# A change to a kernel

A Trainium2 kernel in raw Bass for eight cores. Each change is traced through the code before it is run; then its result is given, and at the end why.

## The inputs

From the reference program:

~~~python
D_MODEL = 1024
BATCH = 8
SEQ = 4096
DEPTH = 1
HEAD_DIM = 64
MIX_WIDTH = D_MODEL
ATTN_WIDTH = 3 * MIX_WIDTH // 4
N_ATTN_HEADS = ATTN_WIDTH // HEAD_DIM
CONV_WIDTH = MIX_WIDTH - ATTN_WIDTH
CONV_KERNEL = 31
DILATION_PATTERNS = ((128, 1), (512, 4), (2048, 16))
ROPE_DIM = HEAD_DIM // 4
ROPE_THETA = 500000.0
D_FF = 2816
FFN_CONV_KERNEL = 3
IN_PROJ_WIDTH = 3 * ATTN_WIDTH + 2 * CONV_WIDTH
DEEPNORM_ALPHA = (2.0 * DEPTH) ** 0.25
DEEPNORM_BETA = (8.0 * DEPTH) ** -0.25
LN_EPS = 1e-5
def setup_inputs(seed: int = 0) -> dict:
    key = jax.random.key(seed)
    ks = jax.random.split(key, 20)
    f32 = jnp.float32
    def nrm(k, shape, scale):
        return jax.random.normal(k, shape, f32) * scale
    x = jax.random.normal(ks[0], (BATCH, SEQ, D_MODEL), f32)
    positions = jnp.broadcast_to(jnp.arange(SEQ, dtype=jnp.int32)[None, :], (BATCH, SEQ))
    return {
        "x": x,
        "positions": positions,
        "w_in": nrm(ks[1], (DEPTH, D_MODEL, IN_PROJ_WIDTH), D_MODEL ** -0.5),
        "b_glu": nrm(ks[2], (DEPTH, 2 * CONV_WIDTH), 0.02),
        "conv_w": nrm(ks[3], (DEPTH, CONV_KERNEL, CONV_WIDTH), CONV_KERNEL ** -0.5),
        "conv_b": nrm(ks[4], (DEPTH, CONV_WIDTH), 0.02),
        "conv_ln_g": 1.0 + nrm(ks[5], (DEPTH, CONV_WIDTH), 0.02),
        "conv_ln_b": nrm(ks[6], (DEPTH, CONV_WIDTH), 0.02),
        "w_out": nrm(ks[7], (DEPTH, MIX_WIDTH, D_MODEL), DEEPNORM_BETA * MIX_WIDTH ** -0.5),
        "ln1_g": 1.0 + nrm(ks[8], (DEPTH, D_MODEL), 0.02),
        "ln1_b": nrm(ks[9], (DEPTH, D_MODEL), 0.02),
        "w_ffn_in": nrm(ks[10], (DEPTH, D_MODEL, 2 * D_FF), D_MODEL ** -0.5),
        "ffn_conv_w": nrm(ks[11], (DEPTH, FFN_CONV_KERNEL, D_FF), FFN_CONV_KERNEL ** -0.5),
        "ffn_conv_b": nrm(ks[12], (DEPTH, D_FF), 0.02),
        "w_ffn_out": nrm(ks[13], (DEPTH, D_FF, D_MODEL), DEEPNORM_BETA * D_FF ** -0.5),
        "ln2_g": 1.0 + nrm(ks[14], (DEPTH, D_MODEL), 0.02),
        "ln2_b": nrm(ks[15], (DEPTH, D_MODEL), 0.02),
    }
~~~

## The kernel

This version passes the check below. Parts that the changes do not touch are left out, as marked.

~~~python
import contextlib
import numpy as np
import concourse.bass as bass
import concourse.mybir as mybir
from concourse.bass_utils import run_bass_kernel_spmd
F32 = mybir.dt.float32
BF16 = mybir.dt.bfloat16
I32 = mybir.dt.int32
ALU = mybir.AluOpType
AF = mybir.ActivationFunctionType
S = 4096
D = 1024
NT = S // 128
IPW = 2816
DFF = 2816
NFC = DFF // 128
ALPHA = float(2.0 ** 0.25)
EPS = 1e-5
PI = float(np.pi)
INVF = [float(v) for v in np.power(np.float32(500000.0), -np.arange(8, dtype=np.float32) / np.float32(8)).astype(np.float32)]
PPW = 160
def AP(t, off, dims):
    return bass.AP(t, off, [list(d) for d in dims])
def attention_steps():
    steps = []
    for hp in range(6):
# ... lines 27 to 39 left out
PREFILL = 6
RATE = 1.17
def fused_schedule(steps):
# ... lines 43 to 45 left out
        for T in range(32 * p, 32 * p + 32):
# ... lines 47 to 49 left out
        atoms.append(("TT", 32 * p + 31))
    for tg in range(8):
        atoms += [("CV", (2 * tg + cc, part)) for cc in range(2) for part in range(4)] + [("CM", tg), ("CQ", tg)]
    seq = [("ldhp", 0), ("ldv16", 0)] + [("ldv", (0, i)) for i in range(4)]
    said = set()
    later = []
    turns = []
    wait_phase = []
    def say(ev):
        seq.append(ev)
        said.add(ev)
    def may(a):
        kind, x = a
        if kind in ("QK", "VV", "TT", "CM", "CQ") or x[1] == 0:
# ... lines 64 to 75 left out
        kind, x = a
# ... lines 77 to 84 left out
        if kind in ("QK", "VV", "TT"):
# ... lines 86 to 98 left out
                          [5, ("c5", 2 * x + 1)], [5, ("c6", 2 * x)], [6, ("c6", 2 * x + 1)]])
    def due():
        for it in later:
            it[0] -= 1
        for it in [it for it in later if it[0] <= 0]:
            later.remove(it)
            say(it[1])
        for p, ev in list(wait_phase):
            if p == 0 or ("qst", 8 * p + 7) in said:
                wait_phase.remove((p, ev))
                say(ev)
    credit = 0.0
    for _ in range(PREFILL * 2):
        due()
        for _ in range(2):
            if atoms and atoms[0][1] < 32 + PREFILL and may(atoms[0]):
                emit(atoms.pop(0))
    K = len(steps)
    wfi = 0
    say(("S", 0))
    for k in range(K + 3):
# ... lines 120 to 124 left out
        if 0 <= v < K and steps[v]["kind"] != 16:
            say(("V", v))
            s = steps[v]
            if s["kind"] == 4:
# ... lines 129 to 131 left out
                if s["h2"]:
                    later.append([2, ("ms", u // 2)])
                    nx = s["hp"] + 1
                    if nx < 6:
                        if s["w"] == 1:
                            wait_phase += [(nx // 2, ("ldhp", nx)), (nx // 2, ("ldv16", nx))]
                        for i in range(4):
                            if s["w"] == min(2 * i + 2, 7):
                                wait_phase.append((nx // 2, ("ldv", (nx, i))))
        due()
        if k % 6 == 5 and wfi < 44:
# ... lines 143 to 161 left out
    def out_tile(j):
        return [("A", (j, 0)), ("E", ("A", j, 0)), ("A", (j, 1)), ("E", ("A", j, 1))]
    for s in range(8):
        if s < 5:
            sch += out_tile(s) + [("S", ("A", s))]
# ... lines 167 to 197 left out
def build():
    nc = bass.Bass("TRN2", target_bir_lowering=False)
    def dram(name, shape, dt, kind):
        return nc.dram_tensor(name, shape, dt, kind=kind)
# ... lines 202 to 210 left out
    QTd = dram("QTd", [6, 128, S], BF16, "Internal")
    KTd = dram("KTd", [6, 128, S], BF16, "Internal")
    Vd = dram("Vd", [6, S, 192], BF16, "Internal")
# ... lines 214 to 218 left out
    NK = len(steps)
    seq = fused_schedule(steps)
    sched = mlp_schedule()
    with contextlib.ExitStack() as st:
        def sb(stack, name, shape, dt):
            return stack.enter_context(nc.sbuf_tensor(name, shape, dt))
        def sem(name):
            return st.enter_context(nc.semaphore(name))
        def sems(name, n):
            return [sem("%s%d" % (name, i)) for i in range(n)]
        ps = st.enter_context(nc.psum_tensor("ps", [128, 4096], F32))
        psb = ps.bitcast(BF16)
        def bank(b, n=512):
            return ps[:, b * 512: b * 512 + n]
        def bank16(b, n):
            return psb[:, b * 1024: b * 1024 + n]
# ... lines 235 to 238 left out
        mbase = sb(st, "s_mbase", [128, 256], BF16)
        m1 = sb(st, "s_m1", [128, 1024], BF16)
        m4 = sb(st, "s_m4", [128, 1024], BF16)
# ... lines 242 to 244 left out
        with contextlib.ExitStack() as su:
# ... lines 246 to 257 left out
            winf = sb(su, "p_winf", [128, 8, 768], BF16)
            xs = [sb(su, "p_xs%d" % i, [128, 8, 128], BF16) for i in range(4)]
            qk = [sb(su, "p_qk%d" % i, [128, 512], BF16) for i in range(2)]
            vt = [sb(su, "p_vt%d" % i, [128, 2, 192], BF16) for i in range(2)]
            qs = [sb(su, "p_qs%d" % i, [128, 4, 512], BF16) for i in range(2)]
            ra = [sb(su, "p_ra%d" % i, [128, 8, 16], F32) for i in range(2)]
            rb = [sb(su, "p_rb%d" % i, [128, 8, 16], F32) for i in range(2)]
# ... lines 265 to 274 left out
                xb = [sb(sa, "a_xb%d" % i, [128, D], BF16) for i in range(2)]
                xT = [sb(sa, "a_xT%d" % i, [128, 4, 8, 128], BF16) for i in range(2)]
                sgt = [sb(sa, "a_sg%d" % i, [128, 512], F32) for i in range(2)]
            qt = [sb(su, "c_qt%d" % i, [128, S], BF16) for i in range(2)]
            kt = [sb(su, "c_kt%d" % i, [128, S], BF16) for i in range(2)]
            v1 = sb(su, "c_v1", [128, 32, 192], BF16)
            v4 = sb(su, "c_v4", [128, 8, 4, 192], BF16)
# ... lines 282 to 303 left out
        l_pp, l_bc, l_pos = sem("l_pp"), sem("l_bc"), sem("l_pos")
        l_win, l_winc, l_wf = sems("l_win", 8), sems("l_winc", 8), sems("l_wf", 8)
        l_wout, l_wfo = sems("l_wout", 8), sems("l_wfo", 8)
        l_xf, l_xst, l_xs, l_vst, l_qst = sems("l_xf", 4), sems("l_xst", 2), sems("l_xs", 4), sems("l_vst", 2), sems("l_qst", 2)
        l_cost = sems("l_cost", 2)
        l_q, l_k, l_mst = sems("l_q", 2), sems("l_k", 2), sems("l_mst", 2)
        l_v1, l_v4, l_v16 = sems("l_v1_", 4), sems("l_v4_", 4), sems("l_v16_", 2)
        l_wfis = sems("l_wfis", 4)
        l_mx, l_xr, l_x1r, l_yst = sems("l_mx", 3), sems("l_xr", 2), sems("l_x1r", 2), sems("l_yst", 4)
        l_wb = sems("l_wb", 3)
        c_pool, c_mask, c_dg, c_rope, c_sin = [sem("c_" + n) for n in ("pool", "mask", "dg", "rope", "sin")]
# ... lines 315 to 317 left out
        b_cv, b_cva, b_sq, b_mean, b_msq, b_m2 = [sem("b_" + n) for n in ("cv", "cva", "sq", "mean", "msq", "m2")]
        b_var, b_rstd, b_n1, b_nx, b_e, b_co = [sem("b_" + n) for n in ("var", "rstd", "n1", "nx", "e", "co")]
        t_S, t_exp, t_mkP, t_mkD, t_pv = [sem("t_" + n) for n in ("S", "exp", "mkP", "mkD", "pv")]
        t_ln, t_rden, t_fin = [sem("t_" + n) for n in ("ln", "rden", "fin")]
        d_mf, d_ev, d_ssq, d_st, d_n, d_x1b, d_xh = [sem("d_" + n) for n in ("mf", "ev", "ssq", "st", "n", "x1b", "xh")]
        d_st0 = sem("d_st0")
        d_hg, d_hu, d_e2, d_e3, d_e4, d_e5, d_e6 = [sem("d_" + n) for n in ("hg", "hu", "e2", "e3", "e4", "e5", "e6")]
        N_POOLC = 17
        on_pool = [k % 3 == 0 for k in range(NK)]
        mkP_no, mkD_no, pv_no, ring_no = [], [], [], []
        nP = nD = nV = 0
# ... lines 329 to 338 left out
        index = {}
# ... lines 340 to 342 left out
        for T in range(32):
# ... lines 344 to 355 left out
        for kind, j in sched:
# ... lines 357 to 360 left out
        def ring_bank(r):
            return 6 + r % 2
# ... lines 363 to 404 left out
        def pe_vv(e, T):
            wait_turn(e, ("VV", T))
            for dc in range(8):
                i = e.matmul(bank(turn_bank[("VV", T)], 256), lhsT=xT[T // 4 % 2][:, T % 4, dc, :] if T < 32 else xs[T % 4][:, dc, :],
                             rhs=(win0 if T < 32 else winf)[:, dc, 512:768], start=(dc == 0), stop=(dc == 7))
            i.then_inc(a_pj, 1)
        def pe_tt(e, T):
            wait_turn(e, ("TT", T))
            e.wait_ge(a_rot, T + 1)
            for c in range(4):
                i = e.transpose(out=bank16(turn_bank[("TT", T)], 512)[:, c * 128:(c + 1) * 128],
                                in_=qk[T % 2][:, c * 128:(c + 1) * 128], identity=ident[:])
            i.then_inc(a_qktr, 1)
        def pe_front(e):
            def xtr(T):
                e.wait_ge(a_cast, T + 1)
                if T >= 2:
                    e.wait_ge(a_xev, T - 1)
                for dc in range(8):
                    i = e.transpose(out=bank16(3 + T % 2, 1024)[:, dc * 128:(dc + 1) * 128], in_=xb[T % 2][:, dc * 128:(dc + 1) * 128],
                                    identity=ident[:])
                i.then_inc(a_xtr, 1)
# ... lines 427 to 455 left out
        def wait_front(e):
            e.wait_ge(a_cvv, 16)
            e.wait_ge(a_sig, 16)
            e.wait_ge(a_u, 16)
            e.wait_ge(a_qkev, 32)
            for s_ in l_xst:
                e.wait_ge(s_, 16 * 4)
        def pe_fused(e):
            e.wait_ge(a_sig, 16)
            e.wait_ge(a_u, 16)
            for kind, x in seq:
                if kind == "S":
                    s = steps[x]
                    hp, lo, d = s["hp"], s["h2"] * 64, s["kind"]
                    if x == 0:
                        wait_front(e)
                    if x == index[(16, hp, 0, 0)]:
                        e.wait_ge(l_q[hp % 2], 16 * (hp // 2 + 1))
                        e.wait_ge(l_k[hp % 2], 16 * (hp // 2 + 1))
                    if x >= 2:
                        e.wait_ge(t_exp, x - 1)
                    o = (x % 2) * 1024
                    for (r, t, qlo, qhi, col) in s["pieces"]:
                        i = e.matmul(ps[:, o + col: o + col + qhi - qlo],
                                     lhsT=AP(kt[hp % 2], lo * S + r + d * 128 * t, [[S, 64], [d, 128]]),
                                     rhs=AP(qt[hp % 2], lo * S + r + d * qlo, [[S, 64], [d, qhi - qlo]]), start=True, stop=True)
                    i.then_inc(t_S, 1)
                elif kind == "V":
                    s = steps[x]
# ... lines 485 to 500 left out
                    if d == 1:
                        if u >= 2:
                            e.wait_ge(t_fin, u - 1)
                        for n, (r, t, qlo, qhi, col) in enumerate(s["pieces"]):
                            i = e.matmul(ps[:, o + qlo - 512 * w: o + qhi - 512 * w], lhsT=v1[:, t, vsl], rhs=p[:, col: col + qhi - qlo],
                                         start=(n == 0), stop=True, skip_group_check=True)
                        if w == 0:
                            last = index[(16, hp, h2, 7)]
                            e.wait_ge(t_mkP, mkP_no[last])
# ... lines 510 to 512 left out
                        for r in range(16):
                            for t in range(2):
                                if 2 * t <= w <= 5 + 2 * t:
                                    c = r * 384 + 192 * t + 32 * w - 64 * t
                                    i = e.matmul(AP(ps, o + r, [[4096, 128], [16, 32]]), lhsT=v16[hp % 2][:, t, r, vsl],
                                                 rhs=pt16[h2][:, c: c + 32], start=False, stop=True, skip_group_check=True)
                    else:
                        for (r, t, qlo, qhi, col) in s["pieces"]:
                            i = e.matmul(AP(ps, o + r + 4 * (qlo - 128 * w), [[4096, 128], [4, qhi - qlo]]), lhsT=v4[:, t, r, vsl],
                                         rhs=p[:, col: col + qhi - qlo], start=False, stop=True, skip_group_check=True)
                    i.then_inc(t_pv, 1)
                elif kind == "QK":
# ... lines 525 to 553 left out
        def wait_fused(e):
            e.wait_ge(t_pv, nV)
            e.wait_ge(t_fin, 96)
            e.wait_ge(t_mkP, nP)
            e.wait_ge(t_mkD, nD)
            e.wait_ge(b_msq, 8)
            e.wait_ge(b_co, 16)
            for s_ in l_mst:
                e.wait_ge(s_, 16 * 24)
            for s_ in l_cost:
                e.wait_ge(s_, 16 * 8)
# ... lines 565 to 619 left out
        def act_qk(e, T):
            e.wait_ge(a_pj, 2 * T + 1)
            if T >= 2:
                e.wait_ge(a_qktr, T - 1)
            e.activation(out=qk[T % 2][:], in_=bank(turn_bank[("QK", T)]), func=AF.Copy).then_inc(a_cp, 1)
        def act_front(e):
            def cast(T):
                e.wait_ge(l_xf[T % 4], 16 * (T // 4 + 1))
                if T >= 2:
                    e.wait_ge(a_xtr, T - 1)
                e.activation(out=xb[T % 2][:], in_=xf[T % 4][:], func=AF.Copy).then_inc(a_cast, 1)
# ... lines 631 to 648 left out
        def chunk_of(k):
            s = steps[k]
            o = (k % 2) * 1024
            if s["kind"] == 16:
                p = pt16[s["h2"]][:, s["rp"] * 768: s["rp"] * 768 + 768].rearrange("p (a b) -> p a b", b=384)
                return AP(ps, o, [[4096, 128], [512, 2], [1, 384]]), p, m16[:].rearrange("p (a b) -> p a b", b=384)
            p = pt[ring_no[k] % 4]
            first, last = s["w"] == 0, s["w"] == 7
            if s["kind"] == 1:
                a, b = (64 if first else 0), (960 if last else 1024)
                return ps[:, o + a: o + b], p[:, a:b], m1[:, a:b]
            a, b = (64 if first else 0), (192 if last else 256)
            return (AP(ps, o + a, [[4096, 128], [256, 4], [1, b - a]]), p[:].rearrange("p (r c) -> p r c", c=256)[:, :, a:b],
                    m4[:].rearrange("p (r c) -> p r c", c=256)[:, :, a:b])
        def act_fused(e):
            for kind, x in seq:
# ... lines 665 to 673 left out
                elif kind == "L":
                    hp, w, h2 = x // 16, x // 2 % 8, x % 2
                    num, den = (slice(0, 64), slice(64, 128)) if h2 == 0 else (slice(64, 128), slice(0, 64))
                    r_ = rd[x // 2 % 2]
                    e.wait_ge(t_pv, pv_no[index[(4, hp, h2, w)]])
                    if x >= 4:
                        e.wait_ge(t_fin, x - 3)
                    e.activation(out=r_[num, :], in_=bank(4 + x % 2)[den, :], func=AF.Ln).then_inc(t_ln, 1)
                    e.wait_ge(t_ln, x + 1)
                    e.activation(out=r_[num, :], in_=r_[num, :], func=AF.Exp, scale=-1.0).then_inc(t_rden, 1)
                elif kind == "qk":
                    act_qk(e, x)
                elif kind == "cv":
                    tg, cc = divmod(x, 2)
                    e.wait_ge(b_cv, x + 1)
                    if x == 0:
                        e.wait_ge(a_qkev, 96)
                        for s_ in l_vst:
                            e.wait_ge(s_, 16 * 48)
                        for s_ in l_qst:
                            e.wait_ge(s_, 32 * 12)
                    if x >= 4:
                        e.wait_ge(b_n1, x - 3)
# ... lines 697 to 721 left out
            def silu(n):
                e.wait_ge(d_e4, n + 1)
                if n >= 2:
                    e.wait_ge(d_e6, n - 1)
                e.activation(out=ss[n % 2][:], in_=tt_[n % 3][:].rearrange("p a b -> p (a b)"), func=AF.Silu).then_inc(d_e5, 1)
# ... lines 727 to 753 left out
        def ln_ev(j):
            return ring[("A" if j[0] == "A" else "O", (j[1], 1))]
        def dve_rope(e):
            n = 0
            def step(i):
                i.then_inc(c_rope, 1)
# ... lines 760 to 796 left out
        ROPE_TO_SIN = 9 + NT + 11
        def dve_rot(e, T):
            tt, o = T % 32, turn_bank[("QK", T)] * 512
            a, b = ra[T % 2], rb[T % 2]
            def pv3(lo, n):
                return AP(ps, o + lo, [[4096, 128], [64, 8], [1, n]])
            def csb(off, n):
                return AP(cs, tt * 32 + off, [[NT * 32, 128], [0, 8], [1, n]])
            e.wait_ge(a_cp, T + 1)
            if T >= 2:
                e.wait_ge(a_rot, T - 1)
            e.tensor_tensor(out=a[:], in0=pv3(0, 16), in1=csb(0, 16), op=ALU.mult)
            e.tensor_tensor(out=b[:, :, 0:8], in0=pv3(8, 8), in1=csb(16, 8), op=ALU.mult)
            e.tensor_tensor(out=b[:, :, 8:16], in0=pv3(0, 8), in1=csb(24, 8), op=ALU.mult).then_inc(a_rp, 1)
            e.wait_ge(a_rp, T + 1)
            e.tensor_tensor(out=AP(qk[T % 2], 0, [[512, 128], [64, 8], [1, 16]]), in0=a[:], in1=b[:], op=ALU.add).then_inc(a_rot, 1)
        def dve_vv(e, T):
            e.wait_ge(a_pj, 2 * T + 2)
            if T >= 2:
                e.wait_ge(l_vst[T % 2], 16 * (T // 2))
            e.tensor_copy(out=AP(vt[T % 2], 0, [[384, 128], [192, 2], [128, 2], [1, 64]]),
                          in_=bank(turn_bank[("VV", T)], 256).rearrange("p (a b c) -> p a b c", b=2, c=64)).then_inc(a_vev, 1)
        def dve_tt(e, T):
            g = T // 4
            e.wait_ge(a_qktr, T + 1)
            if T % 4 == 0 and g >= 2:
                e.wait_ge(l_qst[g % 2], 32 * (g // 2))
            e.tensor_copy(out=qs[g % 2][:, :, (T % 4) * 128:(T % 4 + 1) * 128],
                          in_=bank16(turn_bank[("TT", T)], 512).rearrange("p (c t) -> p c t", t=128)).then_inc(a_qkev, 1)
        def dve_front(e):
            def xev(T):
                g = T // 4
                e.wait_ge(a_xtr, T + 1)
                if T % 4 == 0 and g >= 2:
                    e.wait_ge(a_cvv, 2 * (g - 1))
                    e.wait_ge(l_xst[g % 2], 16 * (g // 2))
                e.tensor_copy(out=xT[g % 2][:, T % 4].rearrange("p c t -> p (c t)"), in_=bank16(3 + T % 2, 1024)).then_inc(a_xev, 1)
# ... lines 834 to 836 left out
            for T in range(32):
# ... lines 838 to 845 left out
                if T % 4 == 3:
                    g = T // 4
                    for cc in range(2):
# ... lines 849 to 851 left out
                        e.scalar_tensor_tensor(out=uTb[:, cc, 16 + g * 512: 16 + (g + 1) * 512], in0=bank(7), scalar=pp[:, 68 + cc:69 + cc],
                                               in1=sgt[n % 2][:], op0=ALU.add, op1=ALU.mult).then_inc(a_u, 1)
            dve_tt(e, 31)
        def dve_fused(e):
            e.wait_ge(c_mask, 16)
            for kind, x in seq:
                if kind == "X" and not on_pool[x]:
                    _, p, m = chunk_of(x)
                    e.wait_ge(t_exp, x + 1)
                    e.tensor_tensor(out=p, in0=p, in1=m, op=ALU.mult).then_inc(t_mkD, 1)
                elif kind == "M":
                    num = slice(0, 64) if x % 2 == 0 else slice(64, 128)
                    e.wait_ge(t_rden, x + 1)
                    if x >= 4:
                        e.wait_ge(l_mst[x // 2 % 2], 16 * (x // 4))
                    e.tensor_tensor(out=ms[x // 2 % 2][num, :], in0=bank(4 + x % 2)[num, :], in1=rd[x // 2 % 2][num, :],
                                    op=ALU.mult).then_inc(t_fin, 1)
                elif kind == "qk":
                    dve_rot(e, x)
                elif kind == "vv":
                    dve_vv(e, x)
                elif kind == "tt":
                    dve_tt(e, x)
                elif kind == "c2":
                    e.wait_ge(b_msq, x + 1)
                    e.wait_ge(b_m2, x + 1)
                    if x:
                        e.wait_ge(b_nx, 6 * x)
                    e.tensor_tensor(out=rstd[:], in0=bank(turn_bank[("CQ", x)]), in1=m2[:], op=ALU.subtract).then_inc(b_var, 1)
                    for cc in range(2):
                        e.tensor_tensor(out=cn[cc][:], in0=cva[(2 * x + cc) % 4][:], in1=bank(turn_bank[("CM", x)]),
                                        op=ALU.subtract).then_inc(b_n1, 1)
                elif kind == "c4":
                    tg, cc = divmod(x, 2)
                    e.wait_ge(b_rstd, 2 * tg + 2)
                    e.wait_ge(b_n1, x + 1)
                    e.tensor_tensor(out=cn[cc][:], in0=cn[cc][:], in1=rstd[:], op=ALU.mult).then_inc(b_nx, 1)
                    e.wait_ge(b_nx, 3 * x + 1)
                    if x >= 2:
                        e.wait_ge(b_co, x - 1)
                    e.tensor_scalar(out=cx[cc][:], in0=cn[cc][:], scalar1=pp[:, 64 + cc:65 + cc], scalar2=pp[:, 66 + cc:67 + cc],
                                    op0=ALU.mult, op1=ALU.add).then_inc(b_nx, 1)
                    e.wait_ge(b_nx, 3 * x + 2)
                    e.tensor_scalar_max(out=ce[cc][:], in0=cx[cc][:], scalar1=-60.0).then_inc(b_nx, 1)
                elif kind == "c6":
                    e.wait_ge(b_e, 3 * x + 3)
                    if x >= 2:
                        e.wait_ge(l_cost[x % 2], 16 * (x // 2))
                    e.tensor_tensor(out=co[x % 2][:], in0=cx[x % 2][:], in1=ce[x % 2][:], op=ALU.mult).then_inc(b_co, 1)
# ... lines 901 to 903 left out
            def gated(n):
                e.wait_ge(d_e5, n + 1)
                e.wait_ge(d_hu, n + 1)
                e.tensor_tensor(out=aT[:, n % NFC, :], in0=bank(4 + n % 2), in1=ss[n % 2][:], op=ALU.mult).then_inc(d_e6, 1)
# ... lines 908 to 959 left out
        def load_win(e, dst, p, sems_):
            for dc in range(8):
                src = win_d.ap()[dc * 128:(dc + 1) * 128, 0:2304].rearrange("p (a b c) -> p a b c", a=3, b=3)[:, :, p, :]
                e.dma_start(out=dst[:, dc, 0:768].rearrange("p (a c) -> p a c", a=3), in_=src).then_inc(sems_[dc], 16)
        def pool_front(e):
            e.memset(ident[:], 0.0).then_inc(c_pool, 1)
            e.wait_ge(c_pool, 1)
            e.affine_select(out=ident[:], in_=ident[:], compare_op=ALU.not_equal, fill=1.0, base=0, pattern=[[-1, 128]],
                            channel_multiplier=1).then_inc(c_pool, 1)
            load_win(e, win0, 0, l_win)
            for t in vt:
                e.memset(t[:], 1.0).then_inc(c_pool, 1)
            for dc in range(8):
                e.dma_start(out=win0[:, dc, 768:1280], in_=win_d.ap()[dc * 128:(dc + 1) * 128, 2304:2816]).then_inc(l_winc[dc], 16)
            e.memset(uTb[:], 0.0).then_inc(c_pool, 1)
            e.memset(onesf[:], 1.0 / 256.0).then_inc(c_pool, 1)
            e.memset(epsT[:], EPS).then_inc(c_pool, 1)
            e.memset(oneT[:], 1.0).then_inc(c_pool, 1)
            e.memset(mbase[:], 1.0).then_inc(c_pool, 1)
            e.wait_ge(c_pool, 9)
            e.affine_select(out=mbase[:], in_=mbase[:], compare_op=ALU.is_ge, fill=0.0, base=0, pattern=[[1, 256]],
                            channel_multiplier=-1).then_inc(c_pool, 1)
            e.wait_ge(c_pool, 10)
            e.affine_select(out=mbase[:], in_=mbase[:], compare_op=ALU.is_ge, fill=0.0, base=128, pattern=[[-1, 256]],
                            channel_multiplier=1).then_inc(c_pool, 1)
            e.wait_ge(c_pool, 11)
            col = 0
            for (j0, n) in ((192, 64), (64, 192), (0, 256), (0, 256), (0, 192), (0, 64)):
                e.tensor_copy(out=m1[:, col:col + n], in_=mbase[:, j0:j0 + n]).then_inc(c_pool, 1)
                col += n
            for (c0, j0, n) in ((0, 192, 64), (64, 64, 128), (192, 0, 64)):
                for r in range(4):
                    e.tensor_copy(out=m4[:, 256 * r + c0: 256 * r + c0 + n], in_=mbase[:, j0:j0 + n]).then_inc(c_mask, 1)
            for r in range(2):
                e.tensor_copy(out=m16[:, 384 * r: 384 * r + 192], in_=mbase[:, 64:256]).then_inc(c_mask, 1)
                e.tensor_copy(out=m16[:, 384 * r + 192: 384 * r + 384], in_=mbase[:, 0:192]).then_inc(c_mask, 1)
            load_win(e, winf, 1, l_wf)
            e.wait_ge(l_pp, 16)
            for cc in range(2):
                for j in range(31):
                    e.tensor_scalar_mul(out=dg[:, cc, j, :], in0=ident[:], scalar1=pp[:, cc * 31 + j: cc * 31 + j + 1]).then_inc(c_dg, 1)
        def pool_fused(e):
            todo = [(c, half) for c in range(NFC) for half in range(2)]
            e.wait_ge(c_mask, 16)
            e.wait_ge(c_pool, N_POOLC)
            for kind, x in seq:
                if kind == "X" and on_pool[x]:
                    _, p, m = chunk_of(x)
                    e.wait_ge(t_exp, x + 1)
                    e.tensor_tensor(out=p, in0=p, in1=m, op=ALU.mult).then_inc(t_mkP, 1)
                elif kind == "wfi":
                    c, half = todo[x]
                    src = wfi_d.ap()[:, half * DFF + c * 128: half * DFF + (c + 1) * 128].rearrange("(dc p) f -> p dc f", p=128)
                    dst = wfis_d.ap()[c].rearrange("p (dc f) -> p dc f", f=256)[:, :, half * 128:(half + 1) * 128]
                    e.dma_start(out=dst, in_=src).then_inc(l_wfis[c % 4], 16)
                elif kind == "wf2":
                    e.wait_ge(a_pj, 128)
                    load_win(e, winf, 2, l_wf)
            e.wait_ge(b_cv, 16)
            for dc in range(8):
                e.dma_start(out=wout_b[:, dc, :], in_=wout_d.ap()[dc * 128:(dc + 1) * 128, :]).then_inc(l_wout[dc], 16)
        def pool_mlp(e):
            wait_fused(e)
# ... lines 1023 to 1067 left out
        def sp_front(e):
            def load_x(T):
                if T >= 4:
                    e.wait_ge(a_cast, T - 3)
                e.dma_start(out=xf[T % 4][:], in_=x_d.ap()[T * 128:(T + 1) * 128, :]).then_inc(l_xf[T % 4], 16)
            load_x(0)
            load_x(1)
            e.dma_start(out=pos_i[:], in_=pos_d.ap()).then_inc(l_pos, 16)
            e.dma_start(out=pp[:], in_=pp_d.ap()).then_inc(l_pp, 16)
            load_x(2)
            load_x(3)
            for T in range(32):
                if T + 4 < 32:
                    load_x(T + 4)
                if T % 4 == 3:
                    g = T // 4
                    e.wait_ge(a_xev, T + 1)
                    e.dma_start(out=xTd.ap()[4 * g:4 * g + 4].rearrange("k p c -> p k c"),
                                in_=xT[g % 2][:].rearrange("p k c t -> p k (c t)")).then_inc(l_xst[g % 2], 16)
                store_v(e, T)
                if T % 4 == 0 and T:
# ... lines 1089 to 1092 left out
        def load_xs(e, T):
            if T == 32:
                for s_ in l_xst:
                    e.wait_ge(s_, 16 * 4)
            if T >= 36:
                e.wait_ge(a_pj, 2 * (T - 4) + 2)
            e.dma_start(out=xs[T % 4][:].rearrange("p c t -> p (c t)"), in_=xTd.ap()[T % 32]).then_inc(l_xs[T % 4], 16)
        def store_v(e, T):
            p, tt = divmod(T, 32)
            e.wait_ge(a_vev, T + 1)
            e.dma_start(out=Vd.ap()[2 * p:2 * p + 2, tt * 128:(tt + 1) * 128, :].rearrange("h t c -> t h c"), in_=vt[T % 2][:]).then_inc(l_vst[T % 2], 16)
        def store_qk(e, g):
            p, sg = divmod(g, 8)
            e.wait_ge(a_qkev, 4 * g + 4)
            for half, dst in ((0, QTd), (1, KTd)):
                e.dma_start(out=dst.ap()[2 * p:2 * p + 2, :, sg * 512:(sg + 1) * 512].rearrange("c p t -> p c t"),
                            in_=qs[g % 2][:, 2 * half:2 * half + 2, :]).then_inc(l_qst[g % 2], 16)
        def sp_fused(e):
            wait_front(e)
            for kind, x in seq:
                if kind == "ldhp":
                    p = x // 2
                    for s_ in l_qst:
                        e.wait_ge(s_, 32 * 4 * (p + 1))
                    for s_ in l_vst:
                        e.wait_ge(s_, 16 * 16 * (p + 1))
                    if x >= 2:
                        e.wait_ge(t_S, index[(4, x - 2, 1, 7)] + 1)
                    e.dma_start(out=qt[x % 2][:], in_=QTd.ap()[x]).then_inc(l_q[x % 2], 16)
                    e.dma_start(out=kt[x % 2][:], in_=KTd.ap()[x]).then_inc(l_k[x % 2], 16)
                elif kind == "ldv16":
                    if x >= 2:
                        e.wait_ge(t_pv, pv_no[index[(4, x - 2, 1, 7)]])
                    for t in range(2):
                        src = Vd.ap()[x, t * 2048:(t + 1) * 2048, :].rearrange("(p r) c -> p (r c)", r=16)
                        e.dma_start(out=v16[x % 2][:, t].rearrange("p r c -> p (r c)"), in_=src).then_inc(l_v16[x % 2], 16)
                elif kind == "ldv":
                    hp, i = x
                    if hp:
                        e.wait_ge(t_pv, pv_no[index[(4, hp - 1, 1, min(2 * i + 2, 7))]])
                    src = Vd.ap()[hp, i * 1024:(i + 1) * 1024, :].rearrange("(t p) c -> p t c", p=128)
                    e.dma_start(out=v1[:, 8 * i:8 * i + 8, :], in_=src).then_inc(l_v1[i], 16)
                    for t in (2 * i, 2 * i + 1):
                        src = Vd.ap()[hp, t * 512:(t + 1) * 512, :].rearrange("(p r) c -> p (r c)", r=4)
                        e.dma_start(out=v4[:, t].rearrange("p r c -> p (r c)"), in_=src).then_inc(l_v4[i], 16)
                elif kind == "ldx":
                    if x >= 36:
                        load_xs(e, x)
                elif kind == "vst":
                    store_v(e, x)
                elif kind == "qst":
                    store_qk(e, x)
                elif kind == "ms":
                    hp, w = divmod(x, 8)
                    e.wait_ge(t_fin, 2 * x + 2)
                    e.dma_start(out=mixTd.ap()[hp, :, w * 512:(w + 1) * 512], in_=ms[x % 2][:]).then_inc(l_mst[x % 2], 16)
                elif kind == "c6":
                    e.wait_ge(b_co, x + 1)
                    e.dma_start(out=mixTd.ap()[6 + x % 2, :, (x // 2) * 512:(x // 2 + 1) * 512], in_=co[x % 2][:]).then_inc(l_cost[x % 2], 16)
            e.wait_ge(b_cv, 16)
            e.dma_start(out=bcv[:], in_=bc_d.ap().partition_broadcast(128)).then_inc(l_bc, 16)
# ... lines 1154 to 1157 left out
            def load_a(j):
                if j >= 3:
                    e.wait_ge(d_mf, ring[("A", (j - 3, 1))] + 1)
                e.dma_start(out=mx[j % 3][:], in_=mixTd.ap()[:, :, j * 128:(j + 1) * 128].rearrange("c p t -> p c t")).then_inc(l_mx[j % 3], 16)
                if j >= 2:
                    e.wait_ge(d_ev, ring[("A", (j - 2, 1))] + 1)
                e.dma_start(out=xr[j % 2][:], in_=x_d.ap()[j * 128:(j + 1) * 128, :]).then_inc(l_xr[j % 2], 16)
            def load_res(tt):
                if tt >= 2:
                    e.wait_ge(d_ev, ring[("O", (tt - 2, 1))] + 1)
                li = ln_no[("A", tt)]
                e.wait_ge(l_yst[li % 4], 16 * (li // 4 + 1))
                e.dma_start(out=x1r[tt % 2][:], in_=x1d.ap()[tt * 128:(tt + 1) * 128, :]).then_inc(l_x1r[tt % 2], 16)
# ... lines 1171 to 1186 left out
            def _(e):
                pe_front(e)
                pe_fused(e)
                pe_mlp(e)
            @block.scalar
            def _(e):
                act_front(e)
                act_fused(e)
                act_mlp(e)
            @block.vector
            def _(e):
                dve_rope(e)
                dve_front(e)
                dve_fused(e)
                dve_mlp(e)
            @block.gpsimd
            def _(e):
                pool_front(e)
                pool_fused(e)
                pool_mlp(e)
            @block.sync
            def _(e):
                sp_front(e)
                sp_fused(e)
                sp_mlp(e)
    return nc
_NC_CACHE = {}
# ... lines 1214 to 1248 left out
def kernel(**inputs):
    if "nc" not in _NC_CACHE:
        _NC_CACHE["nc"] = build()
    nc = _NC_CACHE["nc"]
    maps = make_in_maps(inputs, 8)
    res = run_bass_kernel_spmd(nc, maps, core_ids=list(range(8)))
    return np.stack([np.asarray(r["out"], np.float32) for r in res.results], axis=0)
~~~

## The check

Each version is built for the chip and then run in the instruction-level simulator with its race detector on. The run must end, and the outputs must be finite and agree with the reference within bounds. A version can fail by a data race, a semaphore race, a deadlock, NaN or inf, wrong values, a read of memory that it has not written, or a refusal by the build. The simulator fills memory that was never written with NaN and refuses most reads of bytes that still belong to an earlier tile.

## Change 1, to the kernel above

~~~diff
--- before.py
+++ after.py
@@ -50,11 +50,15 @@
         atoms.append(("TT", 32 * p + 31))
     for tg in range(8):
         atoms += [("CV", (2 * tg + cc, part)) for cc in range(2) for part in range(4)] + [("CM", tg), ("CQ", tg)]
-    seq = [("ldhp", 0), ("ldv16", 0)] + [("ldv", (0, i)) for i in range(4)]
+    seq = []
     said = set()
     later = []
     turns = []
     wait_phase = []
+    def load_pair(hp):
+        for n in range(4):
+            later.extend([[n + 1, ("ldq", 4 * hp + n)], [n + 4, ("pm", 4 * hp + n)]])
+        later.append([5, ("ldv16", hp)])
     def say(ev):
         seq.append(ev)
         said.add(ev)
@@ -99,15 +103,20 @@
                           [5, ("c5", 2 * x + 1)], [5, ("c6", 2 * x)], [6, ("c6", 2 * x + 1)]])
     def due():
         for it in later:
-            it[0] -= 1
+            it[0] = it[0] - 1
         for it in [it for it in later if it[0] <= 0]:
             later.remove(it)
             say(it[1])
         for p, ev in list(wait_phase):
             if p == 0 or ("qst", 8 * p + 7) in said:
                 wait_phase.remove((p, ev))
-                say(ev)
+                if ev[0] == "pair":
+                    load_pair(ev[1])
+                else:
+                    say(ev)
     credit = 0.0
+    load_pair(0)
+    later.extend([[5, ("ldv", (0, i))] for i in range(4)])
     for _ in range(PREFILL * 2):
         due()
         for _ in range(2):
@@ -134,7 +143,7 @@
                     nx = s["hp"] + 1
                     if nx < 6:
                         if s["w"] == 1:
-                            wait_phase += [(nx // 2, ("ldhp", nx)), (nx // 2, ("ldv16", nx))]
+                            wait_phase.append((nx // 2, ("pair", nx)))
                         for i in range(4):
                             if s["w"] == min(2 * i + 2, 7):
                                 wait_phase.append((nx // 2, ("ldv", (nx, i))))
@@ -258,7 +267,7 @@
             winf = sb(su, "p_winf", [128, 8, 768], BF16)
             xs = [sb(su, "p_xs%d" % i, [128, 8, 128], BF16) for i in range(4)]
             qk = [sb(su, "p_qk%d" % i, [128, 512], BF16) for i in range(2)]
-            vt = [sb(su, "p_vt%d" % i, [128, 2, 192], BF16) for i in range(2)]
+            vt = [sb(su, "p_vt%d" % i, [128, 2, 192], BF16) for i in range(4)]
             qs = [sb(su, "p_qs%d" % i, [128, 4, 512], BF16) for i in range(2)]
             ra = [sb(su, "p_ra%d" % i, [128, 8, 16], F32) for i in range(2)]
             rb = [sb(su, "p_rb%d" % i, [128, 8, 16], F32) for i in range(2)]
@@ -275,6 +284,7 @@
                 xb = [sb(sa, "a_xb%d" % i, [128, D], BF16) for i in range(2)]
                 xT = [sb(sa, "a_xT%d" % i, [128, 4, 8, 128], BF16) for i in range(2)]
                 sgt = [sb(sa, "a_sg%d" % i, [128, 512], F32) for i in range(2)]
+            stg = [sb(su, "c_stg%d" % i, [128, 1024], BF16) for i in range(4)]
             qt = [sb(su, "c_qt%d" % i, [128, S], BF16) for i in range(2)]
             kt = [sb(su, "c_kt%d" % i, [128, S], BF16) for i in range(2)]
             v1 = sb(su, "c_v1", [128, 32, 192], BF16)
@@ -304,9 +314,9 @@
         l_pp, l_bc, l_pos = sem("l_pp"), sem("l_bc"), sem("l_pos")
         l_win, l_winc, l_wf = sems("l_win", 8), sems("l_winc", 8), sems("l_wf", 8)
         l_wout, l_wfo = sems("l_wout", 8), sems("l_wfo", 8)
-        l_xf, l_xst, l_xs, l_vst, l_qst = sems("l_xf", 4), sems("l_xst", 2), sems("l_xs", 4), sems("l_vst", 2), sems("l_qst", 2)
+        l_xf, l_xst, l_xs, l_vst, l_qst = sems("l_xf", 4), sems("l_xst", 2), sems("l_xs", 4), sems("l_vst", 4), sems("l_qst", 2)
         l_cost = sems("l_cost", 2)
-        l_q, l_k, l_mst = sems("l_q", 2), sems("l_k", 2), sems("l_mst", 2)
+        l_stg, l_k, l_mst = sems("l_stg", 4), sems("l_k", 2), sems("l_mst", 2)
         l_v1, l_v4, l_v16 = sems("l_v1_", 4), sems("l_v4_", 4), sems("l_v16_", 2)
         l_wfis = sems("l_wfis", 4)
         l_mx, l_xr, l_x1r, l_yst = sems("l_mx", 3), sems("l_xr", 2), sems("l_x1r", 2), sems("l_yst", 4)
@@ -318,11 +328,12 @@
         b_cv, b_cva, b_sq, b_mean, b_msq, b_m2 = [sem("b_" + n) for n in ("cv", "cva", "sq", "mean", "msq", "m2")]
         b_var, b_rstd, b_n1, b_nx, b_e, b_co = [sem("b_" + n) for n in ("var", "rstd", "n1", "nx", "e", "co")]
         t_S, t_exp, t_mkP, t_mkD, t_pv = [sem("t_" + n) for n in ("S", "exp", "mkP", "mkD", "pv")]
+        t_pm = sem("t_pm")
         t_ln, t_rden, t_fin = [sem("t_" + n) for n in ("ln", "rden", "fin")]
         d_mf, d_ev, d_ssq, d_st, d_n, d_x1b, d_xh = [sem("d_" + n) for n in ("mf", "ev", "ssq", "st", "n", "x1b", "xh")]
         d_st0 = sem("d_st0")
         d_hg, d_hu, d_e2, d_e3, d_e4, d_e5, d_e6 = [sem("d_" + n) for n in ("hg", "hu", "e2", "e3", "e4", "e5", "e6")]
-        N_POOLC = 17
+        N_POOLC = 13
         on_pool = [k % 3 == 0 for k in range(NK)]
         mkP_no, mkD_no, pv_no, ring_no = [], [], [], []
         nP = nD = nV = 0
@@ -470,15 +481,21 @@
                     if x == 0:
                         wait_front(e)
                     if x == index[(16, hp, 0, 0)]:
-                        e.wait_ge(l_q[hp % 2], 16 * (hp // 2 + 1))
+                        e.wait_ge(t_pm, 4 * (hp + 1))
                         e.wait_ge(l_k[hp % 2], 16 * (hp // 2 + 1))
                     if x >= 2:
                         e.wait_ge(t_exp, x - 1)
                     o = (x % 2) * 1024
                     for (r, t, qlo, qhi, col) in s["pieces"]:
-                        i = e.matmul(ps[:, o + col: o + col + qhi - qlo],
-                                     lhsT=AP(kt[hp % 2], lo * S + r + d * 128 * t, [[S, 64], [d, 128]]),
-                                     rhs=AP(qt[hp % 2], lo * S + r + d * qlo, [[S, 64], [d, qhi - qlo]]), start=True, stop=True)
+                        n = qhi - qlo
+                        k_ = AP(kt[hp % 2], lo * S + r + d * 128 * t, [[S, 64], [d, 128]])
+                        if d == 16:
+                            q_ = AP(qt[hp % 2], lo * S + r * 256 + qlo, [[S, 64], [1, n]])
+                        elif d == 4:
+                            q_ = AP(qt[hp % 2], lo * S + r * 256 + qlo // 4, [[S, 64], [1024, 4], [1, n // 4]])
+                        else:
+                            q_ = AP(qt[hp % 2], lo * S + qlo // 16, [[S, 64], [256, 16], [1, n // 16]])
+                        i = e.matmul(ps[:, o + col: o + col + n], lhsT=k_, rhs=q_, start=True, stop=True)
                     i.then_inc(t_S, 1)
                 elif kind == "V":
                     s = steps[x]
@@ -502,8 +519,8 @@
                         if u >= 2:
                             e.wait_ge(t_fin, u - 1)
                         for n, (r, t, qlo, qhi, col) in enumerate(s["pieces"]):
-                            i = e.matmul(ps[:, o + qlo - 512 * w: o + qhi - 512 * w], lhsT=v1[:, t, vsl], rhs=p[:, col: col + qhi - qlo],
-                                         start=(n == 0), stop=True, skip_group_check=True)
+                            i = e.matmul(AP(ps, o + qlo // 16 - 32 * w, [[4096, 128], [32, 16], [1, (qhi - qlo) // 16]]), lhsT=v1[:, t, vsl],
+                                         rhs=p[:, col: col + qhi - qlo], start=(n == 0), stop=True, skip_group_check=True)
                         if w == 0:
                             last = index[(16, hp, h2, 7)]
                             e.wait_ge(t_mkP, mkP_no[last])
@@ -514,11 +531,11 @@
                             for t in range(2):
                                 if 2 * t <= w <= 5 + 2 * t:
                                     c = r * 384 + 192 * t + 32 * w - 64 * t
-                                    i = e.matmul(AP(ps, o + r, [[4096, 128], [16, 32]]), lhsT=v16[hp % 2][:, t, r, vsl],
+                                    i = e.matmul(ps[:, o + 32 * r: o + 32 * r + 32], lhsT=v16[hp % 2][:, t, r, vsl],
                                                  rhs=pt16[h2][:, c: c + 32], start=False, stop=True, skip_group_check=True)
                     else:
                         for (r, t, qlo, qhi, col) in s["pieces"]:
-                            i = e.matmul(AP(ps, o + r + 4 * (qlo - 128 * w), [[4096, 128], [4, qhi - qlo]]), lhsT=v4[:, t, r, vsl],
+                            i = e.matmul(AP(ps, o + 32 * r + qlo // 4 - 32 * w, [[4096, 128], [128, 4], [1, (qhi - qlo) // 4]]), lhsT=v4[:, t, r, vsl],
                                          rhs=p[:, col: col + qhi - qlo], start=False, stop=True, skip_group_check=True)
                     i.then_inc(t_pv, 1)
                 elif kind == "QK":
@@ -689,7 +706,7 @@
                     if x == 0:
                         e.wait_ge(a_qkev, 96)
                         for s_ in l_vst:
-                            e.wait_ge(s_, 16 * 48)
+                            e.wait_ge(s_, 16 * 24)
                         for s_ in l_qst:
                             e.wait_ge(s_, 32 * 12)
                     if x >= 4:
@@ -812,9 +829,9 @@
             e.tensor_tensor(out=AP(qk[T % 2], 0, [[512, 128], [64, 8], [1, 16]]), in0=a[:], in1=b[:], op=ALU.add).then_inc(a_rot, 1)
         def dve_vv(e, T):
             e.wait_ge(a_pj, 2 * T + 2)
-            if T >= 2:
-                e.wait_ge(l_vst[T % 2], 16 * (T // 2))
-            e.tensor_copy(out=AP(vt[T % 2], 0, [[384, 128], [192, 2], [128, 2], [1, 64]]),
+            if T >= 4:
+                e.wait_ge(l_vst[T % 4], 16 * (T // 4))
+            e.tensor_copy(out=AP(vt[T % 4], 0, [[384, 128], [192, 2], [128, 2], [1, 64]]),
                           in_=bank(turn_bank[("VV", T)], 256).rearrange("p (a b c) -> p a b c", b=2, c=64)).then_inc(a_vev, 1)
         def dve_tt(e, T):
             g = T // 4
@@ -853,7 +870,7 @@
                                                in1=sgt[n % 2][:], op0=ALU.add, op1=ALU.mult).then_inc(a_u, 1)
             dve_tt(e, 31)
         def dve_fused(e):
-            e.wait_ge(c_mask, 16)
+            e.wait_ge(c_mask, 22)
             for kind, x in seq:
                 if kind == "X" and not on_pool[x]:
                     _, p, m = chunk_of(x)
@@ -864,8 +881,9 @@
                     e.wait_ge(t_rden, x + 1)
                     if x >= 4:
                         e.wait_ge(l_mst[x // 2 % 2], 16 * (x // 4))
-                    e.tensor_tensor(out=ms[x // 2 % 2][num, :], in0=bank(4 + x % 2)[num, :], in1=rd[x // 2 % 2][num, :],
-                                    op=ALU.mult).then_inc(t_fin, 1)
+                    e.tensor_tensor(out=ms[x // 2 % 2][num, :].rearrange("p (m r) -> p r m", r=16),
+                                    in0=bank(4 + x % 2)[num, :].rearrange("p (r m) -> p r m", r=16),
+                                    in1=rd[x // 2 % 2][num, :].rearrange("p (r m) -> p r m", r=16), op=ALU.mult).then_inc(t_fin, 1)
                 elif kind == "qk":
                     dve_rot(e, x)
                 elif kind == "vv":
@@ -976,20 +994,22 @@
             e.memset(epsT[:], EPS).then_inc(c_pool, 1)
             e.memset(oneT[:], 1.0).then_inc(c_pool, 1)
             e.memset(mbase[:], 1.0).then_inc(c_pool, 1)
-            e.wait_ge(c_pool, 9)
+            e.wait_ge(c_pool, 11)
             e.affine_select(out=mbase[:], in_=mbase[:], compare_op=ALU.is_ge, fill=0.0, base=0, pattern=[[1, 256]],
                             channel_multiplier=-1).then_inc(c_pool, 1)
-            e.wait_ge(c_pool, 10)
+            e.wait_ge(c_pool, 12)
             e.affine_select(out=mbase[:], in_=mbase[:], compare_op=ALU.is_ge, fill=0.0, base=128, pattern=[[-1, 256]],
                             channel_multiplier=1).then_inc(c_pool, 1)
-            e.wait_ge(c_pool, 11)
+            e.wait_ge(c_pool, 13)
             col = 0
             for (j0, n) in ((192, 64), (64, 192), (0, 256), (0, 256), (0, 192), (0, 64)):
-                e.tensor_copy(out=m1[:, col:col + n], in_=mbase[:, j0:j0 + n]).then_inc(c_pool, 1)
+                e.tensor_copy(out=m1[:, col:col + n].rearrange("p (r m) -> p r m", r=16),
+                              in_=AP(mbase, j0, [[256, 128], [1, 16], [16, n // 16]])).then_inc(c_mask, 1)
                 col += n
             for (c0, j0, n) in ((0, 192, 64), (64, 64, 128), (192, 0, 64)):
                 for r in range(4):
-                    e.tensor_copy(out=m4[:, 256 * r + c0: 256 * r + c0 + n], in_=mbase[:, j0:j0 + n]).then_inc(c_mask, 1)
+                    e.tensor_copy(out=m4[:, 256 * r + c0: 256 * r + c0 + n].rearrange("p (r m) -> p r m", r=4),
+                                  in_=AP(mbase, j0, [[256, 128], [1, 4], [4, n // 4]])).then_inc(c_mask, 1)
             for r in range(2):
                 e.tensor_copy(out=m16[:, 384 * r: 384 * r + 192], in_=mbase[:, 64:256]).then_inc(c_mask, 1)
                 e.tensor_copy(out=m16[:, 384 * r + 192: 384 * r + 384], in_=mbase[:, 0:192]).then_inc(c_mask, 1)
@@ -1000,13 +1020,20 @@
                     e.tensor_scalar_mul(out=dg[:, cc, j, :], in0=ident[:], scalar1=pp[:, cc * 31 + j: cc * 31 + j + 1]).then_inc(c_dg, 1)
         def pool_fused(e):
             todo = [(c, half) for c in range(NFC) for half in range(2)]
-            e.wait_ge(c_mask, 16)
+            e.wait_ge(c_mask, 22)
             e.wait_ge(c_pool, N_POOLC)
             for kind, x in seq:
                 if kind == "X" and on_pool[x]:
                     _, p, m = chunk_of(x)
                     e.wait_ge(t_exp, x + 1)
                     e.tensor_tensor(out=p, in0=p, in1=m, op=ALU.mult).then_inc(t_mkP, 1)
+                elif kind == "pm":
+                    hp, i = divmod(x, 4)
+                    if hp >= 2 and i == 0:
+                        e.wait_ge(t_S, index[(4, hp - 2, 1, 7)] + 1)
+                    e.wait_ge(l_stg[i], 16 * (hp + 1))
+                    e.tensor_copy(out=AP(qt[hp % 2], 64 * i, [[S, 128], [256, 16], [1, 64]]),
+                                  in_=AP(stg[i], 0, [[1024, 128], [1, 16], [16, 64]])).then_inc(t_pm, 1)
                 elif kind == "wfi":
                     c, half = todo[x]
                     src = wfi_d.ap()[:, half * DFF + c * 128: half * DFF + (c + 1) * 128].rearrange("(dc p) f -> p dc f", p=128)
@@ -1074,11 +1101,11 @@
             load_x(1)
             e.dma_start(out=pos_i[:], in_=pos_d.ap()).then_inc(l_pos, 16)
             e.dma_start(out=pp[:], in_=pp_d.ap()).then_inc(l_pp, 16)
-            load_x(2)
-            load_x(3)
+            for T in range(2, 8):
+                load_x(T)
             for T in range(32):
-                if T + 4 < 32:
-                    load_x(T + 4)
+                if T + 8 < 32:
+                    load_x(T + 8)
                 if T % 4 == 3:
                     g = T // 4
                     e.wait_ge(a_xev, T + 1)
@@ -1100,7 +1127,7 @@
         def store_v(e, T):
             p, tt = divmod(T, 32)
             e.wait_ge(a_vev, T + 1)
-            e.dma_start(out=Vd.ap()[2 * p:2 * p + 2, tt * 128:(tt + 1) * 128, :].rearrange("h t c -> t h c"), in_=vt[T % 2][:]).then_inc(l_vst[T % 2], 16)
+            e.dma_start(out=Vd.ap()[2 * p:2 * p + 2, tt * 128:(tt + 1) * 128, :].rearrange("h t c -> t h c"), in_=vt[T % 4][:]).then_inc(l_vst[T % 4], 16)
         def store_qk(e, g):
             p, sg = divmod(g, 8)
             e.wait_ge(a_qkev, 4 * g + 4)
@@ -1110,16 +1137,20 @@
         def sp_fused(e):
             wait_front(e)
             for kind, x in seq:
-                if kind == "ldhp":
-                    p = x // 2
-                    for s_ in l_qst:
-                        e.wait_ge(s_, 32 * 4 * (p + 1))
-                    for s_ in l_vst:
-                        e.wait_ge(s_, 16 * 16 * (p + 1))
-                    if x >= 2:
-                        e.wait_ge(t_S, index[(4, x - 2, 1, 7)] + 1)
-                    e.dma_start(out=qt[x % 2][:], in_=QTd.ap()[x]).then_inc(l_q[x % 2], 16)
-                    e.dma_start(out=kt[x % 2][:], in_=KTd.ap()[x]).then_inc(l_k[x % 2], 16)
+                if kind == "ldq":
+                    hp, i = divmod(x, 4)
+                    if i == 0:
+                        p = hp // 2
+                        for s_ in l_qst:
+                            e.wait_ge(s_, 32 * 4 * (p + 1))
+                        for s_ in l_vst:
+                            e.wait_ge(s_, 16 * 8 * (p + 1))
+                        if hp >= 2:
+                            e.wait_ge(t_S, index[(4, hp - 2, 1, 7)] + 1)
+                        e.dma_start(out=kt[hp % 2][:], in_=KTd.ap()[hp]).then_inc(l_k[hp % 2], 16)
+                    if hp:
+                        e.wait_ge(t_pm, x - 3)
+                    e.dma_start(out=stg[i][:], in_=QTd.ap()[hp, :, 1024 * i:1024 * (i + 1)]).then_inc(l_stg[i], 16)
                 elif kind == "ldv16":
                     if x >= 2:
                         e.wait_ge(t_pv, pv_no[index[(4, x - 2, 1, 7)]])
~~~

### Trace

1. Hunks in order.
 - Schedule: `seq` starts empty. `load_pair` queues `ldq`, `pm` and `ldv16` in `later`; `("pair", nx)` replaces `ldhp`/`ldv16`.
 - `vt` goes from 2 to 4 buffers and `l_vst` from 2 to 4 semaphores. `stg` (4 x 2 KiB), `l_stg` and `t_pm` are new; `l_q` goes.
 - `N_POOLC` 17 to 13; `c_mask` waits 16 to 22.
 - PE: `S` reads `qt` in a permuted layout; `V` writes PSUM in a permuted layout.
 - ACT `cv` wait, DVE `dve_vv`, and DVE `M`, which undoes the permutation.
 - Pool: new `c_pool` numbers, permuted `m1`/`m4` copies, new `pm`.
 - SP: `load_x` runs 8 ahead; `store_v` uses `T % 4`; `ldq` replaces `ldhp`.

2. Query layout. `pm` writes `AP(qt[hp % 2], 64 * i, [[S, 128], [256, 16], [1, 64]])` from `[[1024, 128], [1, 16], [16, 64]]`. Stage token 16m+r lands at 256r+64i+m, so token 16M+r sits at 256r+M. With i=3 the last element is 192+63+15*256=4095, which is inside the row.

3. Does each dilation read that layout correctly?
 - d=16: token r+16q is at 256r+q; the code reads `r * 256 + qlo`, step 1. Right.
 - d=4: token r+4q, with q=4m+a, is residue r+4a, so 256r+1024a+m. The code has `[1024, 4], [1, n // 4]` from `r * 256 + qlo // 4`. Right if qlo divides by 4.
 - d=1: `[256, 16], [1, n // 16]` from `qlo // 16`, right if qlo divides by 16.

 `attention_steps` is partly left out, but the mask widths (64, 192, 256, 256, 192, 64 and 64, 128, 64) with their j0 put the piece starts at 512w+{0,0,64,192,320,448} and 128w+{0,0,64}. All divide.

4. Masks. For d=1 a score column is r*(n/16)+m inside its piece. `m1[...]rearrange("p (r m) -> p r m", r=16)` takes `mbase` at j0+r+16m, the same query. `m4` uses j0+a+4m, matching the order (a, m). `m16` keeps the natural order and d=16 does too. The edge cuts 64/960 and 64/192 fall on piece borders, so permuting inside pieces leaves them valid.

5. PSUM positions in `V`. Token 512w+16m+r should go to 32r+m.
 - d=1: `o + qlo // 16 - 32 * w`, `[32, 16], [1, n/16]`. For qlo=512w+448, n=64 this is 28+32r+{0..3}, last 511.
 - d=4: 32r+128a+(qlo/4-32w). Residue r+4a times 32 agrees.
 - d=16: 32r to 32r+32 agrees.

 All stay in one bank, and the d=1 pieces together name all 512 columns, so after the `start=(n == 0)` piece clears the bank's bits the others overwrite or add as before, which is the rule the Trainium skill's PSUM page gives for `first_mm`.

6. Evacuation. The `L` activations fill `rd` in bank order. `M` reads bank and `rd` as `(r m)` and writes `ms` as `(m r)`, column 16m+r. Both inputs carry the same view; only one is in PSUM. `ms` is therefore in token order for the store.

7. `c_pool`: ident 1, select 2, four `vt` 6, `uTb` 7, `onesf` 8, `epsT` 9, `oneT` 10, `mbase` 11. The waits 11, 12, 13 fit and the total is 13. `c_mask`: 6+12+4=22. Both readers wait 22. Any literal `c_pool` wait in the left-out parts (`dve_front`, `pe_front`) cannot be checked.

8. `vt` slots. `dve_vv(4)` waits `l_vst[0]` >= 16, store 0; T=95 waits `l_vst[3]` >= 368, which is 23 stores, tile 91. One store per semaphore is in flight, because the next needs `a_vev` behind that wait. Phase totals are 8 per semaphore: 16*8*(p+1), and 16*24 at `cv`. All agree.

9. Can `load_x` 8 ahead deadlock? `load_x(7)` waits `a_cast` 4; that needs `a_xtr` 2, which needs no `xev`. `pos` and `pp` are issued earlier. `dve_vv(T)` needs `store_v(T-4)`, behind `load_x(T+4)` waiting `a_cast` T+1, and cast T precedes VV T anyway. `xev(4g)` needs the `xTd` store of g-2 at trip 4g-5, behind `load_x(4g+3)` waiting `a_cast` 4g, that is cast 4g-1, which needs only `xtr(4g-3)`. No cycle. Slot `xf[T % 4]` is released by cast T-4, exactly what T-3 says.

10. Staging semaphores. `ldq` x=4hp+i waits `t_pm` >= x-3, pm x-4 done, the same stage slot. `pm` waits `l_stg[i]` >= 16(hp+1): one load per pair. `qt[hp % 2]` is guarded at i=0 by `t_S` past hp-2; Pool's later pieces follow that wait. PE waits `t_pm` >= 4(hp+1). kt keeps its own `t_S` and `l_k` waits.

11. Event order for pair 0. The first `due()` says `ldq` 0, first in `seq`; `pm` 0..3 come at dues 4..7; `ldv16` and `ldv` at due 5, behind the `l_vst` waits of `ldq` 0. The prefill has 12 dues, so all precede `("S", 0)`. A later pair starts at w=1 of the previous head pair and ends seven dues on, well before its first S if `qst` 8p+7 has been said by then.

12. Could `ldv` be said before `ldq` 0 when the `qst` comes late? `pair` goes through `later`, while a pending `ldv` is said at once. About 78 phase-1 atoms remain after prefill, done by roughly step 67; pair 2 is offered near step 73 and `ldv` 0 about four steps later. Even if late, `store_v(63)` waits `a_vev` 64, behind DVE waits on stores up to tile 59; only `ldv` 3, at w=7, reads tiles 60 to 63. No unordered read follows from the printed lines.

13. Region reuse. `stg` takes bytes freed from the front stack. SP calls `wait_front` before any `ldq`; Pool's qt writes follow `l_stg`, so the same wait orders them. At the end, `wait_fused` on `t_pv` covers every `pm` through PE's `t_pm` wait.

14. Space grows by 8 KiB plus 1.5 KiB per partition. The allocations are partly left out, so the total cannot be formed. The 3-D moving operand against a 2-D output has equal element counts; Pool copies touch SBUF only.

15. Weighing. No printed line breaks. The riskiest new access is Pool's write of `qt` under PE's reads, closed by `e.wait_ge(t_S, index[(4, hp - 2, 1, 7)] + 1)` and by `e.wait_ge(t_pm, 4 * (hp + 1))`. What remains is unseen space and unseen `c_pool` waits. The forecast is a pass.

Verdict before the run: it passes the check (chance of passing: 82 in 100).

### Result

The version passed the check. It also gave the right result on a Trainium2 chip.

## Why change 1 passed

A near version failed with a data race:

~~~text
RaceCondition: Single-core race (core 0)
READ(s_mbase) without proper synchronization with prior op WRITE(s_mbase) which is Pool instruction #31, but this READ is only synchronized with Pool instructions through #29.
Prior Instruction I-25403 :  PL Memset out=[dt.bfloat16@s_mbase_set:[[256, 128], [1, 256]]] mode=Const constant=16256  update:S[c_pool]++1
Current Instruction I-25405 :  PL TensorScalarAffineSelect out=[dt.bfloat16@s_mbase_set:[[256, 128], [1, 256]]] in=[R[Pool_zero], dt.bfloat16@s_mbase_set:[[256, 128], [1, 256]]] base=0 pattern=[[1, 256]] channel_multiplier=-1 compare_op=AluOpType.is_ge fill_value=nan  update:S[c_pool]++1
~~~

From that version to this one:

~~~diff
--- before.py
+++ after.py
@@ -334,5 +334,5 @@
         d_st0 = sem("d_st0")
         d_hg, d_hu, d_e2, d_e3, d_e4, d_e5, d_e6 = [sem("d_" + n) for n in ("hg", "hu", "e2", "e3", "e4", "e5", "e6")]
-        N_POOLC = 11
+        N_POOLC = 13
         on_pool = [k % 3 == 0 for k in range(NK)]
         mkP_no, mkD_no, pv_no, ring_no = [], [], [], []
@@ -995,11 +995,11 @@
             e.memset(oneT[:], 1.0).then_inc(c_pool, 1)
             e.memset(mbase[:], 1.0).then_inc(c_pool, 1)
-            e.wait_ge(c_pool, 9)
+            e.wait_ge(c_pool, 11)
             e.affine_select(out=mbase[:], in_=mbase[:], compare_op=ALU.is_ge, fill=0.0, base=0, pattern=[[1, 256]],
                             channel_multiplier=-1).then_inc(c_pool, 1)
-            e.wait_ge(c_pool, 10)
+            e.wait_ge(c_pool, 12)
             e.affine_select(out=mbase[:], in_=mbase[:], compare_op=ALU.is_ge, fill=0.0, base=128, pattern=[[-1, 256]],
                             channel_multiplier=1).then_inc(c_pool, 1)
-            e.wait_ge(c_pool, 11)
+            e.wait_ge(c_pool, 13)
             col = 0
             for (j0, n) in ((192, 64), (64, 192), (0, 256), (0, 256), (0, 192), (0, 64)):
~~~

Widening `vt` to four buffers adds two increments of `c_pool` ahead of `mbase`, because `for t in vt:` signals once per tile. The code gives the count: `ident` memset 1, its select 2, four `vt` memsets 6, `uTb` 7, `onesf` 8, `epsT` 9, `oneT` 10, `mbase` 11. So `e.wait_ge(c_pool, 11)` proves the `mbase` memset finished, 12 the first select on it, 13 the second, before the mask copies read it.

The near version kept 9, 10 and 11. Its wait of 9 is met when `epsT` is done, two Pool instructions short. The message says so: the select I-25405 reads `s_mbase`, written by memset I-25403, "Pool instruction #31", yet is synchronized only "through #29". The kernel before the change had two `vt` tiles, so `mbase` was increment 9 there and the same literals were right. The waits of 10 and 11, and the wait on `N_POOLC = 11`, would be short by two as well (not run to that point).

The deciding rule, that a Pool read must be properly synchronized with its producer, here by a wait, is the detector's, in the message. The Trainium skill's GPSIMD page warns of stale reads when a different core wrote the partitions. Memset and select both start at partition 0, so each core likely reads its own. No chip run of the near version is shown.

The trace in hindsight. The forecast was right. Step 7 decided it: its recount of `c_pool` to 11, 12, 13 is what the near version got wrong, though step 15 named the `qt` write as the riskiest place instead.

Step 9 is false in "which needs only `xtr(4g-3)`": `cast(4g-1)` also waits on `l_xf[T % 4]`, filled by `load_x(4g-1)`, issued at trip 4g-9 (before the loop for g=2), so no cycle follows.

Step 12 ("About 78", "roughly step 67", "near step 73") rests on schedule lines left out. Steps 3 and 4 inferred the piece starts from the mask widths. Steps 7 and 14 left open unseen `c_pool` waits and the space total; the pass settles that neither fails this check.

To carry over. When a change alters how many tiles a loop of signalling memsets covers, recount every later literal wait on that semaphore from its first increment.
